# A change to a kernel

A Trainium2 kernel in raw Bass. Each change is traced through the code before it is run; then its result is given, and at the end why.

## The inputs

From the reference program:

~~~python
D_MODEL = 1024
BATCH = 1
SEQ = 256
DEPTH = 2
N_MIXERS = 2
N_META = 16
GRID_W = 64
NA_KH = 8
NA_KW = 16
NA_HEADS = 16
NA_HEAD_DIM = D_MODEL // NA_HEADS
DA_HEADS = 8
DA_HEAD_DIM = D_MODEL // (2 * DA_HEADS)
T5_BUCKETS = 32
T5_MAX_DIST = 128
Q_BLOCK = 128
D_FF = int(math.ceil(8 * D_MODEL / 3 / 128)) * 128
FFN_RES = 0.5
RMS_EPS = 1e-6
N_A_LAYERS = (DEPTH + 1) // 2
N_B_LAYERS = DEPTH // 2
DEPTH_2 = 1
D_MIX = D_MODEL
D_POOL = D_MIX // 2
D_LRU = D_MIX - D_POOL
POOL_WINDOWS = (2, 4, 8, 16)
N_POOL_GROUPS = len(POOL_WINDOWS)
POOL_GROUP_WIDTH = D_POOL // N_POOL_GROUPS
LRU_HEADS = 8
LRU_BLOCK = D_LRU // LRU_HEADS
CONV_WIDTH = 4
LRU_C = 8.0
D_FF_2 = 4 * D_MODEL
PLE_DIM = 256
D_IN_PROJ = D_POOL + D_LRU + D_LRU
DEPTH_3 = 1
D_MIX_3 = D_MODEL
CONV_CH = D_MIX_3 // 2
CONV_GROUPS = 8
CONV_K = 3
N_HEADS = 8
N_KV_HEADS = 2
HEAD_DIM = 64
ATTN_WIDTH = N_HEADS * HEAD_DIM
KV_WIDTH = N_KV_HEADS * HEAD_DIM
IN_WIDTH = 3 * CONV_CH + ATTN_WIDTH + 2 * KV_WIDTH
def setup_inputs(seed=0):
    out = dict(first_inputs(seed))
    for name, value in second_inputs(seed + 1).items():
        if name != "x":
            out[name + "_2"] = value
    for name, value in third_inputs(seed + 2).items():
        if name != "x":
            out[name + "_3"] = value
    return out
def setup_inputs(seed=0):
    import zlib
    import numpy as np
    out = dict(_drawn_inputs(seed))
    spreads = {}
    factors = {'da_subln_g': 3.508,
     'pool_b_2': 8.0,
     'pool_scale_2': 3.65,
     'conv_b_2': 6.313,
     'gate_a_b_2': 35.149,
     'gate_x_b_2': 8.0,
     'norm_ple_g_2': 8.0,
     'b_ple_gate_2': 34.911,
     'q_norm_g_3': 6.002,
     'k_norm_g_3': 7.578,
     'sinks_3': 48.939,
     'attn_out_g_3': 2.676,
     'conv_out_g_3': 2.82}
    for name, (base, spread) in spreads.items():
        noise = np.random.default_rng([zlib.crc32(name.encode()), seed]).standard_normal(out[name].shape)
        drawn = base * np.exp(spread * noise) if base else spread * noise
        out[name] = jnp.asarray(drawn.astype(out[name].dtype))
    for name, factor in factors.items():
        out[name] = (out[name] * factor).astype(out[name].dtype)
    return out
~~~

## The kernel

This version passes the check below. Parts that the changes do not touch are left out, as marked.

~~~python
import math
from contextlib import ExitStack, contextmanager
import numpy as np
import concourse.bass as bass
from concourse import mybir
F32 = mybir.dt.float32
F32R = mybir.dt.float32r
U32 = mybir.dt.uint32
ALU = mybir.AluOpType
ACT = mybir.ActivationFunctionType
AX = mybir.AxisListType.X
P = 128
D = 1024
DC = D // P
SEQ = 256
META = 16
T1 = SEQ + META
F = 2816
FC = F // P
F2 = 4096
F2C = F2 // P
NH = 16
GRID_W, ROWS = 64, 4
NA_KH, NA_KW = 8, 16
DH = 8
WH = 8
BUCKETS = 32
REL1 = 2 * T1 - 1
REL3 = 3 * P - 1
EPS = 1e-6
LAMBDA_INIT = 0.8 - 0.6 * math.exp(-0.3)
NEG = -1e30
SLOTS = 4
SLOT = 1024
STRIP = META + 2 * P + META + P
BLOCK = 256
TOPK = 16
PER_HEAD = 26
EXPERTS = P * P
PH = 8
ROWS_RING = 8
COLS = {}
# ... lines 43 to 52 left out
NCOL = _n
# ... lines 54 to 56 left out
        self.w, self.blocks, self.cols, self.width = w, blocks, cols, width
# ... lines 58 to 70 left out
    def loops(self):
        out = []
        if self.peeled:
            out.append((0, self.peeled, 1))
        rest = self.blocks - self.peeled - self.tail
        if rest:
            assert rest % self.body == 0
            turns = rest // self.body
            if turns > 1:
                assert self.body * len(self.kunits) % SLOTS == 0
            out.append((self.peeled, self.body, turns))
        if self.tail:
            out.append((self.blocks - self.tail, self.tail, 1))
        return out
@contextmanager
def turns_of(eng, turns):
    if turns == 1:
        yield 0
    else:
        with eng.Fori(0, turns) as i:
            yield i
def program(nc, dram, out):
    ctx = ExitStack()
    def sb(name, shape, dt=F32):
        return ctx.enter_context(nc.sbuf_tensor(name, shape, dt))
    def sem(name):
        return ctx.enter_context(nc.semaphore(name))
    def tenants(*lots):
        out = []
        for lot in lots[:-1]:
            with ExitStack() as stay:
                out.append([stay.enter_context(nc.sbuf_tensor(*t)) for t in lot])
        out.append([sb(*t) for t in lots[-1]])
        return out
    h = sb("h", [P, DC, T1])
    xh = sb("xh", [P, DC, T1], F32R)
    xl = sb("xl", [P, DC, T1], F32R)
    sq = sb("sq", [P, DC, T1])
    br = sb("br", [P, DC, T1])
# ... lines 110 to 119 left out
    pt = sb("pt", [P, 2, 3, P])
# ... lines 121 to 141 left out
    hid1 = [t[:, 0:FC * T1].rearrange("p (c t) -> p c t", t=T1) for t in (hidh, hidl)]
    hid2 = [t[:, :].rearrange("p (c t) -> p c t", t=SEQ) for t in (hidh, hidl)]
# ... lines 144 to 154 left out
    psum = ctx.enter_context(nc.psum_tensor("psum", [P, 8, 512], F32))
    bank = [psum[:, n, :] for n in range(8)]
# ... lines 157 to 160 left out
    xh_ready = sem("xh_ready")
    hid_f = sem("hid_f")
    hid_hi = sem("hid_hi")
    hid_lo = sem("hid_lo")
# ... lines 165 to 167 left out
    act_evac = sem("act_evac")
# ... lines 169 to 171 left out
    h_ready = sem("h_ready")
# ... lines 173 to 175 left out
    xn_ready = sem("xn_ready")
    dve_step = sem("dve_step")
# ... lines 178 to 195 left out
    pt_copied = sem("pt_copied")
    o_ready = sem("o_ready")
    o_taken = sem("o_taken")
# ... lines 199 to 223 left out
    L = {}
    order = []
    def layer(name, x):
        L[name] = x
        order.append(name)
    def layers(l, k):
        layer(f"gu{l}{k}", Layer(dram[f"gu{l}{k}"], FC, [4, 4], width=T1, body=4, peeled=2, paired=True))
        layer(f"dn{l}{k}", Layer(dram[f"dn{l}{k}"], 4, [4, 4, 4, 4, 3, 3], width=T1, body=2, peeled=0))
# ... lines 232 to 256 left out
        x.u0, x.h0, x.e0, x.a0 = len(units), hh, e, a
        for _ in range(x.blocks):
# ... lines 259 to 271 left out
    def by(i, per, value):
        return value if i is None else i * per + value
    def stream_layer(sp, x):
        nk = len(x.kunits)
        for b0, nb, turns in x.loops():
# ... lines 277 to 291 left out
    def act_split(act, n, i=None, per=0):
        width, number = units[n]
        if number is None:
            return
        act.wait_ge(landed[n % SLOTS], by(i, per * 16 // SLOTS, 16 * (n // SLOTS + 1)))
        if n >= SLOTS:
            act.wait_ge(unit_done, by(i, per, n - SLOTS + 1))
        act.activation(wh[:, n % SLOTS, 0:width], raw[:, n % SLOTS, 0:width], ACT.Copy).then_inc(hi_done, 1)
    def dve_split(v, n, i=None, per=0):
        width, number = units[n]
        if number is None:
            return
        v.wait_ge(hi_done, by(i, per, number + 1))
        v.tensor_tensor(wl[:, n % SLOTS, 0:width], raw[:, n % SLOTS, 0:width],
                        wh[:, n % SLOTS, 0:width].bitcast(F32), ALU.subtract).then_inc(split_done, 1)
    def walk(eng, x, split, tasks=None, after=None, unroll=False):
        nk = len(x.kunits)
        loops = [(b, 1, 1) for b in range(x.blocks)] if unroll else x.loops()
        for b0, nb, turns in loops:
            with turns_of(eng, turns) as i:
                i = i if turns > 1 else None
                for b in range(nb):
# ... lines 314 to 322 left out
                    if after is not None:
                        after(b0 + b, i, nb)
    def product_block(pe, x, b, off, nb, i, rhs, banks, before_k=None, before_tile=None, out_ap=None):
        nk = len(x.kunits)
        for j, (k0, kn) in enumerate(x.kunits):
            n = x.u0 + (off + b) * nk + j
            s = n % SLOTS
            if x.raw:
                pe.wait_ge(landed[s], by(i, nb * nk // SLOTS * 16, 16 * (n // SLOTS + 1)))
            else:
                pe.wait_ge(split_done, by(i, nb * nk, units[n][1] + 1))
            for m in range(x.tiles):
                if j == 0 and before_tile is not None:
                    before_tile(m)
                for k in range(kn):
                    if before_k is not None and m == 0:
                        before_k(k0 + k)
                    dst = out_ap(m) if out_ap is not None else bank[banks[m]][:, 0:x.width]
                    first, last = k0 + k == 0, k0 + k == x.k - 1
                    w_ = slice(k * x.cols + m * P, k * x.cols + (m + 1) * P)
                    if x.raw:
                        mm = pe.matmul(dst, raw[:, s, w_], rhs(k0 + k), start=first, stop=last)
                    else:
                        xh_, xl_ = rhs(k0 + k)
                        pe.matmul(dst, wh[:, s, w_], xh_, start=first, stop=False)
                        pe.matmul(dst, wh[:, s, w_], xl_, start=False, stop=False)
                        mm = pe.matmul(dst, wl[:, s, w_], xh_, start=False, stop=last)
                if m == x.tiles - 1:
                    mm.then_inc(unit_done, 1)
                elif j == nk - 1 and x.halves:
                    mm.then_inc(half_done, 1)
    def xn(width):
        return lambda k: (xh[:, k, 0:width], xl[:, k, 0:width])
    def product(pe, x, rhs, before_k=None, taken=None, taken0=None):
        taken = evac_done if taken is None else taken
        taken0 = x.e0 if taken0 is None else taken0
        for b0, nb, turns in x.loops():
            with turns_of(pe, turns) as i:
                for b in range(nb):
                    def before_tile(m, b=b):
                        n = 2 * (b0 + b - 2) + m + 1
                        if turns > 1:
                            pe.wait_ge(taken, i * (2 * nb) + (taken0 + n))
                        elif b0 + b >= 2:
                            pe.wait_ge(taken, taken0 + n)
                    product_block(pe, x, b, b0, nb, i if turns > 1 else None, rhs,
                                  [2 * ((b0 + b) % 2), 2 * ((b0 + b) % 2) + 1],
                                  before_k if (b0 + b == 0 and turns == 1) else None, before_tile)
    def gate_up(pe, x):
        for b0, nb, turns in x.loops():
            with turns_of(pe, turns) as i:
                for b in range(nb):
                    up = b % 2
                    def before_tile(m, b=b, up=up):
                        n = 2 * ((b0 + b) // 2 - 1) + m + 1
                        if b0 + b >= 2:
                            base = (x.e0 if up else x.a0) + n
                            pe.wait_ge(evac_done if up else act_evac, base if turns == 1 else i * nb + base)
                    def before_k(k):
                        pe.wait_ge(xn_ready, seq_pe["xn"] + k + 1)
                    product_block(pe, x, b, b0, nb, i if turns > 1 else None, xn(x.width),
                                  [2 * up, 2 * up + 1], before_k if b0 + b == 0 else None, before_tile)
        seq_pe["xn"] += DC
    seq_pe = {"xn": 0, "sq": 0, "hid": 0}
    def pe_norm(pe, width, n=DC):
        for c in range(n):
            seq_pe["sq"] += 1
            pe.wait_ge(sq_ready, seq_pe["sq"])
            mm = pe.matmul(bank[4][:, 0:width], ones[:], sq[:, c, 0:width], start=(c == 0), stop=(c == n - 1))
        mm.then_inc(ss_ready, 1)
    def pe_xn(pe):
        def wait(k):
            pe.wait_ge(xn_ready, seq_pe["xn"] + k + 1)
        return wait
    def pe_ffn(pe, l, k):
        gate_up(pe, L[f"gu{l}{k}"])
        x, g = L[f"dn{l}{k}"], L[f"gu{l}{k}"]
        seq_pe["hid"] += FC
        pe.wait_ge(hid_lo, seq_pe["hid"])
        product(pe, x, lambda c: (hid1[0][:, c, :], hid1[1][:, c, :]))
    def span(n):
        return slice(META + n * P, META + (n + 1) * P) if n < 2 else slice(0, META)
    def wd(n):
        return P if n < 2 else META
    def pe_values(pe, src, ntok, nchunk, first):
        for j in range(ntok):
            if j >= 2:
                pe.wait_ge(vt_copied, first + j - 1)
            for c in range(nchunk):
                b = bank[4 + 2 * (j % 2) + c // 4]
                mm = pe.transpose(b[0:wd(j), (c % 4) * P:(c % 4 + 1) * P], src(c)[:, span(j)], ident[:])
            mm.then_inc(vt_turned, 1)
    def pe_attention(pe, items):
        def scores(n):
            if n >= 2:
                pe.wait_ge(logit_ready, att0["pe"] + n - 1)
            items[n]["scores"](pe, n).then_inc(s_ready, 1)
        N = len(items)
        scores(0)
        scores(1)
        for n in range(N):
            it = items[n]
            pe.wait_ge(p_ready, att0["pe"] + n + 1)
            if n >= 2:
                pe.wait_ge(pt_copied, att0["pe"] + n - 1)
            for j, c0, rows in it["keys"]:
                mm = pe.transpose(bank[4 + n % 2][0:rows, j * P:j * P + it["q"]],
                                  pr[0:it["q"], n % 2, 0, c0:c0 + rows], ident[0:it["q"], 0:it["q"]])
            mm.then_inc(pt_ready, 1)
            if n + 2 < N:
                scores(n + 2)
            pe.wait_ge(pt_copied, att0["pe"] + n + 1)
            if n >= 2:
                pe.wait_ge(o_taken, att0["pe"] + n - 1)
            ks = it["keys"]
            for a_, (j, _, rows) in enumerate(ks):
                mm = pe.matmul(it["out"](bank[6 + n % 2]), it["v"](j, rows), pt[0:rows, n % 2, j, 0:it["q"]],
                               start=(a_ == 0), stop=(a_ == len(ks) - 1))
            mm.then_inc(o_ready, 1)
        att0["pe"] += N
    att0 = {"pe": 0, "act": 0, "dve": 0}
    GRID_KEYS = [(0, META, P), (1, META + P, P), (2, 0, META)]
    DAB0 = [P, 0, META + P]
    def na_items():
        items = []
        for hd in range(NH):
            c, r = hd // 2, 64 * (hd % 2)
            for i in range(2):
                def scores(pe, n, c=c, r=r, i=i):
                    return pe.matmul(bank[n % 2][:, 0:T1], qkv[r:r + 64, c, span(i)], qkv[r:r + 64, 8 + c, :],
                                     start=True, stop=True)
                items.append(dict(
                    q=P, scores=scores, maps=1, keys=GRID_KEYS, width=T1,
                    bias=bias[:, i, hd, :], init=NEG,
                    v=lambda j, rows, hd=hd: vt[0:rows, j, hd * 64:hd * 64 + 64],
                    out=lambda b, r=r: b[r:r + 64, 0:P], rows=(r, r + 64), dst=att[r:r + 64, c, span(i)]))
        return items
    def da_items():
        items = []
        for hd in range(DH):
            for i in range(3):
                def scores(pe, n, hd=hd, i=i):
                    for s in range(2):
                        mm = pe.matmul(bank[2 * (n % 2) + s][0:wd(i), 0:T1], qkv[64 * s:64 * s + 64, hd, span(i)],
                                       qkv[64 * s:64 * s + 64, 8 + hd, :], start=True, stop=True)
                    return mm
                items.append(dict(
                    q=wd(i), scores=scores, maps=2, keys=GRID_KEYS, width=T1,
                    bias=dab[0:wd(i), hd, DAB0[i]:DAB0[i] + T1], init=NEG,
                    v=lambda j, rows, hd=hd: vt[0:rows, j, hd * P:hd * P + P],
                    out=lambda b, i=i: b[:, 0:wd(i)], rows=(0, P), dst=att[:, hd, span(i)]))
        return items
    def wa_items():
        items = []
# ... lines 477 to 481 left out
                def scores(pe, n, hd=hd, r=r, kv=kv, i=i, nk=nk):
                    return pe.matmul(bank[n % 2][:, 0:nk], w2[r:r + 64, 12 + hd // 2, i * P:(i + 1) * P],
                                     w2[r:r + 64, 16 + kv, 0:nk], start=True, stop=True)
# ... lines 485 to 491 left out
    def act_attention(act, items):
        base = att0["act"]
        def copy(n):
            act.wait_ge(pt_ready, base + n + 1)
            it = items[n]
            ks, q = it["keys"], it["q"]
            full = [j for j, _, rows in ks if rows == P]
            src = bank[4 + n % 2][:, 0:len(full) * P].rearrange("p (j q) -> p j q", q=P)[:, :, 0:q]
            ins = act.copy(pt[:, n % 2, 0:len(full), 0:q], src)
            if len(full) < len(ks):
                ins = act.copy(pt[0:META, n % 2, 2, 0:q], bank[4 + n % 2][0:META, 2 * P:2 * P + q])
            ins.then_inc(pt_copied, 1)
        for n, it in enumerate(items):
            act.wait_ge(logit_ready, base + n + 1)
# ... lines 506 to 509 left out
            if "sink" in it:
                ins = act.activation(stat[:, n % 2, 3:4], sinks[:, it["sink"]:it["sink"] + 1], ACT.Exp,
                                     bias=stat[:, n % 2, 0:1])
            ins.then_inc(exp_done, 1)
            if n >= 1:
                copy(n - 1)
        copy(len(items) - 1)
        att0["act"] += len(items)
    step = {"dve": 0, "act": 0}
    def did(ins):
        step["dve"] += 1
        return ins.then_inc(dve_step, 1)
    def settle(v):
        v.wait_ge(dve_step, step["dve"])
    def adid(ins):
        step["act"] += 1
        return ins.then_inc(act_step, 1)
    def asettle(act):
        act.wait_ge(act_step, step["act"])
    def dve_attention(v, items):
        base = att0["dve"]
        def finish(n):
            it, b = items[n], n % 2
            q, w = it["q"], it["width"]
            v.wait_ge(exp_done, base + n + 1)
            st = stat[0:q, b]
            if "sink" in it:
                did(v.tensor_tensor(st[:, 2:3], st[:, 2:3], st[:, 3:4], ALU.add))
                settle(v)
            m = it["maps"]
            did(v.reciprocal(st[:, 4:4 + m], st[:, 2:2 + m]))
            settle(v)
            if m == 1:
                v.tensor_scalar(pr[0:q, b, 0, 0:w], pr[0:q, b, 0, 0:w], st[:, 4:5], None,
                                ALU.mult).then_inc(p_ready, 1)
            else:
                did(v.tensor_tensor(st[:, 5:6], st[:, 5:6], small[0:q, 3:4], ALU.mult))
                did(v.tensor_scalar(pr[0:q, b, 0, 0:w], pr[0:q, b, 0, 0:w], st[:, 4:5], None, ALU.mult))
                settle(v)
                v.scalar_tensor_tensor(out=pr[0:q, b, 0, 0:w], in0=pr[0:q, b, 1, 0:w], scalar=st[:, 5:6],
                                       in1=pr[0:q, b, 0, 0:w], op0=ALU.mult, op1=ALU.add).then_inc(p_ready, 1)
        def take(n):
            it = items[n]
            v.wait_ge(o_ready, base + n + 1)
            v.tensor_copy(it["dst"], it["out"](bank[6 + n % 2])).then_inc(o_taken, 1)
        for n, it in enumerate(items):
            b, q, w = n % 2, it["q"], it["width"]
            v.wait_ge(s_ready, base + n + 1)
            if n >= 2:
                v.wait_ge(pt_ready, base + n - 1)
            for s in range(it["maps"]):
                sbank = bank[(n % 2) * it["maps"] + s]
                did(v.tensor_tensor_reduce(pr[0:q, b, s, 0:w], sbank[0:q, 0:w], it["bias"], 1.0, it["init"],
                                           ALU.add, ALU.max, stat[0:q, b, 6 + s:7 + s]))
            settle(v)
            v.tensor_scalar(stat[0:q, b, 0:it["maps"]], stat[0:q, b, 6:6 + it["maps"]], -1.0, None,
                            ALU.mult).then_inc(logit_ready, 1)
            if n >= 1:
                finish(n - 1)
            if n >= 2:
                take(n - 2)
        finish(len(items) - 1)
        take(len(items) - 2)
        take(len(items) - 1)
        att0["dve"] += len(items)
    def col(name, c=0, n=1):
        return cols[:, COLS[name][0] + c:COLS[name][0] + c + n]
    def ng(l, k):
        return lambda c: col("norm_g", (l * 6 + k) * DC + c)
    def tile_waits(v, x, b0, b, m, nb, turns, i):
        nk = len(x.kunits)
        if m == 0 and x.halves:
            base = x.h0 + b0 + b + 1
            v.wait_ge(half_done, base if turns == 1 else i * nb + base)
        else:
            base = x.u0 + (b0 + b + 1) * nk
            v.wait_ge(unit_done, base if turns == 1 else i * (nb * nk) + base)
    def evacuate(v, x, body, unroll=False):
        def tasks(b, i, nb):
            for m in range(x.tiles):
                tile_waits(v, x, 0, b, m, nb, 1 if i is None else 2, i)
                t = x.tiles * b + m
                body(bank[2 * (b % 2) + m][:, 0:x.width], t, None if i is None else i * (nb * x.tiles) + t)
        walk(v, x, dve_split, tasks, unroll=unroll)
    def at(view, t, reg):
        if reg is None:
            return view[:, t, :]
        return view[:, bass.ds(reg, 1), :].rearrange("p a t -> p (a t)")
    def colat(name, t, reg):
        c0 = COLS[name][0]
        if reg is None:
            return cols[:, c0 + t:c0 + t + 1]
        return cols[:, bass.ds(reg + c0, 1)]
    seq = {"h": 0, "ss": 0, "rms": 0, "xf": 0, "hid": 0, "vhid": 0, "xh": 0}
    def act_square(act, c, src, width):
        act.activation(sq[:, c, 0:width], src, ACT.Square).then_inc(sq_ready, 1)
    def act_root(act, width):
        seq["ss"] += 1
        act.wait_ge(ss_ready, seq["ss"])
        act.activation(bank[5][:, 0:width], bank[4][:, 0:width], ACT.Sqrt, bias=eps[:],
                       scale=1.0 / D).then_inc(rms_ready, 1)
    def act_leading(act, src, wait, width, n=DC):
        for c in range(n):
            wait(c)
            act.activation(xh[:, c, 0:width], src(c), ACT.Copy).then_inc(xh_ready, 1)
    def hc(c, width):
        return h[:, c, :] if width == T1 else h[:, c, META:T1]
    def act_prenorm(act, width, squared=False, split=True):
        if not squared:
            for c in range(DC):
                seq["h"] += 1
                act.wait_ge(h_ready, seq["h"])
                act_square(act, c, hc(c, width), width)
        act_root(act, width)
        if split:
            seq["xf"] += DC
            act_leading(act, lambda c: br[:, c, 0:width],
                        lambda c: act.wait_ge(xf_ready, seq["xf"] - DC + c + 1), width)
    def act_squares_of(act, x, src):
        def tasks(b, i, nb):
            for t in (2 * b, 2 * b + 1):
                act.wait_ge(evac_done, x.e0 + t + 1)
                act_square(act, t, src(t), x.width)
        walk(act, x, act_split, tasks, unroll=True)
    def act_postnorm(act, x):
        act_squares_of(act, x, lambda c: br[:, c, 0:x.width])
        act_root(act, x.width)
    def act_ffn(act, l, k):
        x = L[f"gu{l}{k}"]
        hid0 = seq["hid"]
        def tasks(b, i, nb):
            for m in range(2):
                t = b // 2 * 2 + m
                if b % 2 == 0:
                    tile_waits(act, x, 0, b, m, nb, 1 if i is None else 2, i)
                    if i is not None or hid0 + t >= 4:
                        act.wait_ge(hid_lo, by(i, nb, max(hid0 + t - 3, 1)))
                    act.activation(sil[:, t % 4, 0:x.width], bank[m][:, 0:x.width],
                                   ACT.Silu).then_inc(act_evac, 1)
                else:
                    act.wait_ge(evac_done, by(i, nb, x.e0 + t + 1))
                    act.activation(at(hid1[0], t, None if i is None else i * nb + t), sil[:, t % 4, 0:x.width],
                                   ACT.Copy).then_inc(hid_hi, 1)
        walk(act, x, act_split, tasks)
        seq["hid"] += FC
        act_postnorm(act, L[f"dn{l}{k}"])
    def dve_inverse(v, width):
        seq["rms"] += 1
        v.wait_ge(rms_ready, seq["rms"])
        did(v.reciprocal(bank[5][:, 0:width], bank[5][:, 0:width]))
        settle(v)
    def dve_rest(v, src, width, n=DC):
        for c in range(n):
            seq["xh"] += 1
            v.wait_ge(xh_ready, seq["xh"])
            v.tensor_tensor(xl[:, c, 0:width], src(c), xh[:, c, 0:width].bitcast(F32),
                            ALU.subtract).then_inc(xn_ready, 1)
    def dve_prenorm(v, g, width, dst=None, shift=None, signal=None):
        final = dst is not None
        dst = (lambda c: br[:, c, 0:width]) if dst is None else dst
        signal = xf_ready if signal is None else signal
        dve_inverse(v, width)
        for c in range(DC):
            ins = v.scalar_tensor_tensor(out=dst(c), in0=hc(c, width), scalar=g(c),
                                         in1=bank[5][:, 0:width], op0=ALU.mult, op1=ALU.mult)
            if shift is None:
                ins.then_inc(signal, 1)
            else:
                did(ins)
        if shift is not None:
            settle(v)
            for c in range(DC):
                v.tensor_scalar(dst(c), dst(c), shift(c), None, ALU.add).then_inc(signal, 1)
        if not final:
            dve_rest(v, dst, width)
    def dve_postnorm(v, g, width, res):
        dve_inverse(v, width)
        for c in range(DC):
            did(v.scalar_tensor_tensor(out=br[:, c, 0:width], in0=br[:, c, 0:width], scalar=g(c),
                                       in1=bank[5][:, 0:width], op0=ALU.mult, op1=ALU.mult))
        settle(v)
        for c in range(DC):
            v.scalar_tensor_tensor(out=h[:, c, 0:width], in0=br[:, c, 0:width], scalar=res,
                                   in1=h[:, c, 0:width], op0=ALU.mult, op1=ALU.add).then_inc(h_ready, 1)
    def dve_ffn(v, l, k):
        x = L[f"gu{l}{k}"]
        hid0 = seq["vhid"]
        def tasks(b, i, nb):
            if b % 2:
                for m in range(2):
                    t = b - 1 + m
                    v.wait_ge(act_evac, by(i, nb, x.a0 + t + 1))
                    tile_waits(v, x, 0, b, m, nb, 1 if i is None else 2, i)
                    v.tensor_tensor(sil[:, t % 4, 0:x.width], sil[:, t % 4, 0:x.width],
                                    bank[2 + m][:, 0:x.width], ALU.mult).then_inc(evac_done, 1)
        def after(b, i, nb):
            if b % 2:
                for m in range(2):
                    t = b - 1 + m
                    v.wait_ge(hid_hi, by(i, nb, hid0 + t + 1))
                    reg = None if i is None else i * nb + t
                    v.tensor_tensor(at(hid1[1], t, reg), sil[:, t % 4, 0:x.width],
                                    at(hid1[0], t, reg).bitcast(F32), ALU.subtract).then_inc(hid_lo, 1)
        walk(v, x, dve_split, tasks, after)
        seq["vhid"] += FC
        evacuate(v, L[f"dn{l}{k}"], lambda b, t, reg: v.tensor_copy(at(br, t, reg), b).then_inc(evac_done, 1),
                 unroll=True)
        dve_postnorm(v, ng(l, 1 if k == 0 else 5), T1, 0.5)
    gcount = {"pe": 0, "act": 0, "dve": 0}
    def act_group(act, srcs, group, wait):
        for n, s in enumerate(srcs):
            wait(n)
            act.activation(sq[:, n, 0:s.shape[-1]], s, ACT.Square).then_inc(gsq, 1)
        for n, s in enumerate(srcs):
            w = s.shape[-1]
            act.wait_ge(gss, gcount["act"] + n + 1)
            act.activation(sq[:, n, 0:w], bank[(4 + n) % 8][:, 0:w], ACT.Sqrt, bias=eps[:],
                           scale=1.0 / group).then_inc(grms, 1)
        gcount["act"] += len(srcs)
    def pe_group(pe, n_items, mat, width):
        for n in range(n_items):
            pe.wait_ge(gsq, gcount["pe"] + n + 1)
            pe.matmul(bank[(4 + n) % 8][:, 0:width], mat, sq[:, n, 0:width], start=True,
                      stop=True).then_inc(gss, 1)
        gcount["pe"] += n_items
    def dve_group(v, items):
        for n, (src, dst, g) in enumerate(items):
            v.wait_ge(grms, gcount["dve"] + n + 1)
            w = src.shape[-1]
            did(v.reciprocal(sq[:, n, 0:w], sq[:, n, 0:w]))
        settle(v)
        for n, (src, dst, g) in enumerate(items):
            w = src.shape[-1]
            v.scalar_tensor_tensor(out=dst, in0=src, scalar=g, in1=sq[:, n, 0:w], op0=ALU.mult,
                                   op1=ALU.mult).then_inc(g_done, 1)
        gcount["dve"] += len(items)
# ... lines 746 to 759 left out
    def _(sp):
        for name in order:
            stream_layer(sp, L[name])
        sp.wait_ge(out_ready, 1)
        sp.dma_start(out.rearrange("c p t -> p c t"), h[:, :, META:T1]).then_inc(stored, 16)
        sp.wait_ge(stored, 16)
    rel_d = dram["rel_scratch"]
    N_CONST = 13
    N_BIAS = 18
    @block.scalar
    def _(act):
# ... lines 771 to 781 left out
        for dst, src in loads:
# ... lines 783 to 793 left out
        seq["xf"] += DC
        act_leading(act, lambda c: br[:, c, :], lambda c: act.wait_ge(xf_ready, c + 1), T1)
        R = REL1 + REL3
        def skewed(dst, offset, width):
            return act.dma_start(dst, bass.AP(tensor=rel_d.tensor, offset=offset,
                                              ap=[[8 * R - 1, P], [R, 8], [1, width]]))
# ... lines 800 to 817 left out
        act_attention(act, na_items())
        act.wait_ge(logit_ready, att0["act"] + 1)
        act.activation(pr[0:META, 0, 0, 0:256], pr[0:META, 0, 0, 0:256], ACT.Exp).then_inc(exp_done, 1)
        act.wait_ge(pt_ready, att0["act"] + 1)
        act.copy(pt[0:META, 0, 0:2, :].rearrange("p a b -> p (a b)"), bank[4][0:META, 0:256]).then_inc(pt_copied, 1)
        att0["act"] += 1
        act_leading(act, lambda c: att[:, c, :],
                    lambda c: act.wait_ge(o_taken, att0["act"]) if c == 0 else None, T1)
        act_postnorm(act, L["o0"])
        act_prenorm(act, T1)
# ... lines 828 to 835 left out
        for dst, src in ((poolw, dram["poolw"]), (gatew[:, 0], dram["gate_a"]), (gatew[:, 1], dram["gate_x"]),
                         (pT, dram["pT"]), (invc, bc(dram["invc"], [[0, P], [SEQ, 4], [1, SEQ]]))):
            act.dma_start(dst, src).then_inc(late_in, 16)
        act_group(act, [att[:, c, :] for c in range(DC)], P,
                  lambda n: act.wait_ge(o_taken, att0["act"]) if n == 0 else None)
        act_leading(act, lambda c: att[:, c, :], lambda c: act.wait_ge(g_done, c + 1), T1)
        act_postnorm(act, L["o1"])
# ... lines 843 to 877 left out
        def up2(b, i, nb):
            for t in (2 * b, 2 * b + 1):
                act.wait_ge(evac_done, by(i, 2 * nb, x.e0 + t + 1))
                act.activation(sil[:, t % 4, 0:SEQ], sil[:, t % 4, 0:SEQ], ACT.Square).then_inc(hid_f, 1)
            for t in (2 * b, 2 * b + 1):
                act.wait_ge(hid_f, by(i, 2 * nb, t + 1))
                act.activation(at(hid2[0], t, None if i is None else i * (2 * nb) + t), sil[:, t % 4, 0:SEQ],
                               ACT.Copy).then_inc(hid_hi, 1)
# ... lines 886 to 891 left out
        def gate2(b, i, nb):
            for m in range(2):
                tile_waits(act, x, 0, b, m, nb, 1, None)
                t = 2 * b + m
                act.activation(br[:, t, 0:SEQ], bank[2 * (b % 2) + m][:, 0:SEQ], ACT.Sigmoid,
                               bias=col("b_ple_gate_2", t)).then_inc(act_evac, 1)
        walk(act, x, act_split, gate2)
        act.activation(cond[:], cond[:], ACT.Silu).then_inc(mod_in, 1)
# ... lines 900 to 910 left out
        act_group(act, [br[:, c, 0:SEQ] for c in range(4)], 64,
                  lambda n: act.wait_ge(o_taken, att0["act"]) if n == 0 else None)
        act_leading(act, lambda c: br[:, (c + 4) % DC, 0:SEQ],
                    lambda c: act.wait_ge(g_done, DC + 6 + c + 1), SEQ)
# ... lines 915 to 931 left out
    def _(pe):
# ... lines 933 to 947 left out
        items = na_items()
# ... lines 949 to 953 left out
        mm.then_inc(s_ready, 1)
        pe.wait_ge(p_ready, att0["pe"] + 1)
        for hd in range(NH):
            mm = pe.transpose(bank[4][0:META, hd * META:(hd + 1) * META], pr[0:META, 0, 0, hd * META:(hd + 1) * META],
                              ident[0:META, 0:META])
        mm.then_inc(pt_ready, 1)
        pe.wait_ge(pt_copied, att0["pe"] + 1)
        pe.wait_ge(o_taken, att0["pe"])
        ptm = pt[0:META, 0, 0:2, :].rearrange("p a b -> p (a b)")
        for hd in range(NH):
            c, r = hd // 2, 64 * (hd % 2)
            mm = pe.matmul(bank[6][r:r + 64, c * META:(c + 1) * META], vt[0:META, 2, hd * 64:hd * 64 + 64],
                           ptm[:, hd * META:(hd + 1) * META], start=True, stop=True)
        mm.then_inc(o_ready, 1)
        att0["pe"] += 1
        product(pe, L["o0"], xn(T1), pe_xn(pe))
        seq_pe["xn"] += DC
        pe_norm(pe, T1)
        pe_norm(pe, T1)
# ... lines 973 to 977 left out
        pe_norm(pe, T1)
        product(pe, L["qkv1"], xn(T1), pe_xn(pe))
        seq_pe["xn"] += DC
        pe.wait_ge(evac_done, L["o1"].e0)
        pe_values(pe, lambda c: qkv[:, 16 + c, :], 3, DC, 3)
        pe.wait_ge(vt_copied, 6)
        pe_attention(pe, da_items())
        pe_group(pe, DC, ones[:], T1)
        product(pe, L["o1"], xn(T1), pe_xn(pe))
        seq_pe["xn"] += DC
        pe_norm(pe, T1)
        pe_norm(pe, T1)
        pe_ffn(pe, 1, 1)
        pe_norm(pe, T1)
        pe_norm(pe, SEQ)
        product(pe, L["in2"], xn(SEQ), pe_xn(pe))
        seq_pe["xn"] += DC
        product(pe, L["proj2"], xn(SEQ), pe_xn(pe))
        seq_pe["xn"] += 2
        pe.wait_ge(evac_done, L["out2"].e0)
        for g in range(2):
            for c in range(4):
                pe.wait_ge(mix_in, c + 1)
                pe.matmul(bank[4 * g + c][:, 0:SEQ], gatew[:, g, c, :], w2[:, c, :], start=True,
                          stop=True).then_inc(mix_out, 1)
        for g in range(4):
            pe.wait_ge(mix_in, 4 + g + 1)
            pe.wait_ge(lru_a, 2 + g)
            pe.matmul(bank[g][:, 0:SEQ], poolw[:, g, :], w2[:, 4 + g, :], start=True, stop=True).then_inc(mix_out, 1)
        product(pe, L["out2"], xn(SEQ), pe_xn(pe))
        seq_pe["xn"] += DC
        pe_norm(pe, SEQ)
        product(pe, L["up2"], xn(SEQ), pe_xn(pe))
        seq_pe["xn"] += DC
        seq_pe["hid"] += F2C
        pe.wait_ge(hid_lo, seq_pe["hid"])
        product(pe, L["dn2"], lambda k: (hid2[0][:, k, :], hid2[1][:, k, :]))
        pe_norm(pe, SEQ)
        product(pe, L["gate2"], xn(SEQ), pe_xn(pe), taken=act_evac, taken0=L["gate2"].a0)
        seq_pe["xn"] += DC
        x = L["ada"]
        pe.wait_ge(mod_in, 1)
        with pe.Fori(0, 6) as i:
            for b in range(4):
                product_block(pe, x, b, 0, 4, i, lambda k: cond[:, k:k + 1], None,
                              out_ap=lambda m, b=b: bank[6 + m][:, bass.ds(i * 8 + 2 * b, 1)])
        pe_norm(pe, SEQ)
        pe_norm(pe, SEQ)
        product(pe, L["in3"], xn(SEQ), pe_xn(pe))
        x = L["v3"]
        pe.wait_ge(evac_done, x.e0 - 1)
        product_block(pe, x, 0, 0, 1, None, xn(SEQ), [2])
        seq_pe["xn"] += DC
        pe_group(pe, 6, halves[:], SEQ)
        pe_group(pe, 4, halves[:], SEQ)
        pe.wait_ge(evac_done, x.e0 + 1)
        pe.wait_ge(grms, gcount["pe"])
        for j in range(2):
            mm = pe.transpose(bank[4][:, j * P:(j + 1) * P], w2[:, 18, j * P:(j + 1) * P], ident[:])
        mm.then_inc(vt_turned, 1)
        pe.wait_ge(vt_copied, 7)
        pe.wait_ge(g_done, DC + 6)
        pe_attention(pe, wa_items())
        pe_group(pe, 4, halves[:], SEQ)
        product(pe, L["out3"], xn(SEQ), pe_xn(pe))
        seq_pe["xn"] += DC
        pe_norm(pe, SEQ)
        product(pe, L["wq3"], xn(SEQ), pe_xn(pe))
        seq_pe["xn"] += DC
        x = L["wq3"]
        pe.wait_ge(evac_done, x.e0 + 16)
# ... lines 1049 to 1051 left out
        for n in range(2 * PH):
            i, hd = n // PH, n % PH
            if n % 2 == 0 and n >= 8:
                pe.wait_ge(tok_copied, n // 2 - 3)
            for ab in range(2):
# ... lines 1057 to 1091 left out
    def _(v):
# ... lines 1093 to 1100 left out
        for n in range(2):
            ins = v.tensor_tensor_reduce(lamv[:, 2 * n, :], lamv[:, 2 * n, :], lamv[:, 2 * n + 1, :], 1.0, 0.0,
                                         ALU.mult, ALU.add, small[:, n:n + 1])
        ins.then_inc(lam_in, 1)
        for n in range(SLOTS):
            dve_split(v, n)
# ... lines 1107 to 1109 left out
        def qkv_evac(name):
            def body(b, t, reg):
                v.tensor_scalar(at(qkv, t, reg), b, colat(name, t, reg), colat("qkv_scale", t, reg), ALU.add,
                                ALU.mult).then_inc(evac_done, 1)
            return body
        def values(first):
            for j in range(3):
                v.wait_ge(vt_turned, first + j + 1)
                for b in range(2):
                    ins = v.tensor_copy(vt[0:wd(j), j, b * 512:(b + 1) * 512], bank[4 + 2 * (j % 2) + b][0:wd(j), :])
                ins.then_inc(vt_copied, 1)
        evacuate(v, L["qkv0"], qkv_evac("na_b_qkv"))
        values(0)
# ... lines 1123 to 1134 left out
        settle(v)
        v.tensor_tensor(lg, lg, st.unsqueeze(2).to_broadcast([META, NH, META]), ALU.subtract).then_inc(logit_ready, 1)
        v.wait_ge(exp_done, base + 1)
        did(v.tensor_reduce(st, lg, AX, ALU.add))
# ... lines 1139 to 1141 left out
        v.tensor_tensor(lg, lg, st.unsqueeze(2).to_broadcast([META, NH, META]), ALU.mult).then_inc(p_ready, 1)
        v.wait_ge(o_ready, base + 1)
        v.tensor_copy(att[:, :, 0:META], bank[6][:, 0:DC * META].rearrange("p (c m) -> p c m", m=META)).then_inc(o_taken, 1)
        att0["dve"] += 1
        dve_rest(v, lambda c: att[:, c, :], T1)
        evacuate(v, L["o0"], lambda b, t, reg: v.tensor_scalar(
            br[:, t, :], b, col("na_b_o", t), None, ALU.add).then_inc(evac_done, 1))
        dve_postnorm(v, ng(0, 3), T1, 1.0)
        dve_prenorm(v, ng(0, 4), T1)
# ... lines 1151 to 1165 left out
        dve_rest(v, lambda c: att[:, c, :], T1)
        evacuate(v, L["o1"], lambda b, t, reg: v.tensor_copy(br[:, t, :], b).then_inc(evac_done, 1))
        dve_postnorm(v, ng(1, 3), T1, 1.0)
        dve_prenorm(v, ng(1, 4), T1)
        dve_ffn(v, 1, 1)
        dve_prenorm(v, lambda c: col("norm_mix_g_2", c), SEQ)
        def in2(b, t, reg):
            dst = att[:, t, META:T1] if t < 8 else w2[:, t, :]
            v.tensor_copy(dst, b).then_inc(evac_done, 1)
# ... lines 1175 to 1178 left out
        for k in range(4):
            settle(v)
            for c in range(4):
# ... lines 1182 to 1185 left out
                else:
                    ins = v.scalar_tensor_tensor(out=w2[:, c, :], in0=src, scalar=w_, in1=w2[:, c, :],
                                                 op0=ALU.mult, op1=ALU.add)
                    if k == 3:
                        ins.then_inc(mix_in, 1)
                    else:
                        did(ins)
# ... lines 1193 to 1208 left out
        did(v.scalar_tensor_tensor(out=p_, in0=p_, scalar=1.0, in1=s_, op0=ALU.add, op1=ALU.mult))
        did(v.tensor_scalar(t_, col("lru_L_2", 0, 4), 0.0, None, ALU.min))
        settle(v)
        did(v.scalar_tensor_tensor(out=t_, in0=p_, scalar=-2.0, in1=t_, op0=ALU.mult, op1=ALU.add))
# ... lines 1213 to 1216 left out
        src = att
        lo = 0
        for n in range(4):
# ... lines 1220 to 1226 left out
            settle(v)
            v.tensor_tensor(w2[:, 4 + n, :], w2[:, 4 + n, :], att[:, n, META:T1], ALU.subtract).then_inc(mix_in, 1)
            src = dst
        v.wait_ge(lru_a, 17)
# ... lines 1231 to 1254 left out
        def residual(b, t, reg):
            v.tensor_tensor(h[:, t, META:T1], b, h[:, t, META:T1], ALU.add).then_inc(evac_done, 1)
# ... lines 1257 to 1260 left out
        def relu(b, i, nb):
            for m in range(2):
                t = 2 * b + m
                tile_waits(v, x, 0, b, m, nb, 1 if i is None else 2, i)
                v.wait_ge(hid_lo, by(i, 2 * nb, hid0 + t - 3))
                v.tensor_scalar(sil[:, t % 4, 0:SEQ], bank[2 * (b % 2) + m][:, 0:SEQ], 0.0, None,
                                ALU.max).then_inc(evac_done, 1)
        def rest_of_square(b, i, nb):
            for t in (2 * b, 2 * b + 1):
                v.wait_ge(hid_hi, by(i, 2 * nb, hid0 + t + 1))
                reg = None if i is None else i * (2 * nb) + t
                v.tensor_tensor(at(hid2[1], t, reg), sil[:, t % 4, 0:SEQ], at(hid2[0], t, reg).bitcast(F32),
                                ALU.subtract).then_inc(hid_lo, 1)
        walk(v, x, dve_split, relu, rest_of_square)
        seq["vhid"] += F2C
# ... lines 1276 to 1278 left out
        def gated(b, i, nb):
            for c in (2 * b, 2 * b + 1):
                v.wait_ge(act_evac, x.a0 + c + 1)
                did(v.tensor_tensor(br[:, c, 0:SEQ], br[:, c, 0:SEQ], proj[:, c, :], ALU.mult))
            settle(v)
            for c in (2 * b, 2 * b + 1):
                v.tensor_tensor(h[:, c, META:T1], h[:, c, META:T1], br[:, c, 0:SEQ], ALU.add).then_inc(h_ready, 1)
        walk(v, x, dve_split, gated)
        dve_prenorm(v, lambda c: col("norm_final_g_2", c), SEQ, dst=lambda c: h[:, c, META:T1], signal=h_ready)
# ... lines 1288 to 1292 left out
        did(v.scalar_tensor_tensor(out=gmod[:, 0:8], in0=mod[:, 8:16], scalar=1.0, in1=col("norm1_g_3", 0, 8),
                                   op0=ALU.add, op1=ALU.mult))
        did(v.scalar_tensor_tensor(out=gmod[:, 8:16], in0=mod[:, 32:40], scalar=1.0, in1=col("norm2_g_3", 0, 8),
                                   op0=ALU.add, op1=ALU.mult))
# ... lines 1297 to 1303 left out
        def v3(b, i, nb):
            tile_waits(v, x, 0, 0, 0, 1, 1, None)
            v.tensor_copy(w2[:, 18, :], bank[2][:, 0:SEQ]).then_inc(evac_done, 1)
# ... lines 1307 to 1324 left out
        for c in range(4):
            v.tensor_tensor(br[:, 4 + c, 0:SEQ], br[:, 4 + c, 0:SEQ], w2[:, c, :], ALU.mult).then_inc(mix_in, 1)
        v.wait_ge(mix_in, 20)
        dve_group(v, [(br[:, 4 + c, 0:SEQ], br[:, 4 + c, 0:SEQ], col("conv_out_g_3", c)) for c in range(4)])
# ... lines 1329 to 1353 left out
        for i in range(2):
# ... lines 1355 to 1357 left out
            with v.Fori(0, PH) as j:
                local = {"n": 0}
                def dd(ins):
                    local["n"] += 1
                    return ins.then_inc(dve_step, 1)
                def ss(alone=False):
                    v.wait_ge(dve_step, j * PER_HEAD + (start + local["n"]))
                    if alone:
                        v.sem_inc(dve_passed, 1)
# ... lines 1367 to 1430 left out
            for b in range(2):
                ins = v.tensor_copy(vt[:, 0, b * 512:(b + 1) * 512], bank[b][:])
            ins.then_inc(tok_copied, 1)
            v.wait_ge(tok_turned, PH + 2 + 2 * i)
            for c in range(DC):
                ins = v.scalar_tensor_tensor(
                    out=h[:, c, span(i)], in0=bank[2 + c // 4][:, (c % 4) * P:(c % 4 + 1) * P],
                    scalar=mod[:, 40 + c:41 + c], in1=h[:, c, span(i)], op0=ALU.mult, op1=ALU.add)
            ins.then_inc(tok_copied if i == 0 else out_ready, 1)
    @block.gpsimd
    def _(pool):
# ... lines 1442 to 1444 left out
        for i in range(2):
            for f in range(2):
                if f == 1:
                    pool.wait_ge(pool_step, n)
                for hd in range(NH):
# ... lines 1450 to 1452 left out
                    ins = pool.tensor_tensor(g, g, m_, ALU.mult if f == 0 else ALU.add)
                    ins.then_inc(pool_step if (i, f, hd) != (1, 1, NH - 1) else na_bias, 1)
        n -= 1
        names = (dram["peer_u"], dram["peer_v"])
# ... lines 1457 to 1491 left out
def t5_bucket_both(rel):
    n = abs(rel)
    half = BUCKETS // 2
    if n < 8:
        b = n
    else:
        b = 8
        while b < half - 1 and n * n >= 64 * 2 ** (b + 1 - 8):
            b += 1
    return b + (half if rel > 0 else 0)
def t5_bucket_causal(dist):
    if dist < 16:
        return dist
    b = 16
    while b < BUCKETS - 1 and dist ** 16 >= 16 ** 16 * 8 ** (b + 1 - 16):
        b += 1
    return b
# ... lines 1509 to 1533 left out
def blocks_of(w, cols=BLOCK):
    k, n = w.shape
    return np.ascontiguousarray(w.reshape(k // P, P, n // cols, cols).transpose(2, 1, 0, 3)).reshape(n // cols, P, -1)
def columns(v):
    return np.asarray(v).reshape(-1, P).T
# ... lines 1539 to 1587 left out
def kernel(**inputs):
    import concourse.bacc as bacc
    from concourse.bass_utils import run_bass_kernel_spmd
    arrays = lay_out({k: np.asarray(v) for k, v in inputs.items()})
    nc = bacc.Bacc("TRN2", target_bir_lowering=False, num_devices=1)
    dram = {k: nc.dram_tensor(f"in_{k}", v.shape, F32, kind="ExternalInput").ap() for k, v in arrays.items()}
    dram["rel_scratch"] = nc.dram_tensor("rel_scratch", (P, 8, REL1 + REL3), F32).ap()
    out = nc.dram_tensor("out_h", (DC, P, SEQ), F32, kind="ExternalOutput").ap()
    program(nc, dram, out)
    r = run_bass_kernel_spmd(nc, [{f"in_{k}": v for k, v in arrays.items()}], core_ids=[0])
    y = r.results[0]["out_h"]
    return np.ascontiguousarray(y.reshape(D, SEQ).T).reshape(1, SEQ, D)
~~~

## The check

Each version is built for the chip and then run in the instruction-level simulator with its race detector on. The run must end, and the outputs must be finite and agree with the reference within bounds. A version can fail by a data race, a semaphore race, a deadlock, NaN or inf, wrong values, a read of memory that it has not written, or a refusal by the build. The simulator fills memory that was never written with NaN and refuses most reads of bytes that still belong to an earlier tile.

## Change 1, to the kernel above

~~~diff
--- before.py
+++ after.py
@@ -367,7 +367,7 @@
                             pe.wait_ge(taken, taken0 + n)
                     product_block(pe, x, b, b0, nb, i if turns > 1 else None, rhs,
                                   [2 * ((b0 + b) % 2), 2 * ((b0 + b) % 2) + 1],
-                                  before_k if (b0 + b == 0 and turns == 1) else None, before_tile)
+                                  before_k if b0 + b == 0 else None, before_tile)
     def gate_up(pe, x):
         for b0, nb, turns in x.loops():
             with turns_of(pe, turns) as i:
@@ -394,12 +394,16 @@
         def wait(k):
             pe.wait_ge(xn_ready, seq_pe["xn"] + k + 1)
         return wait
+    def pe_hid(pe, n):
+        def wait(k):
+            pe.wait_ge(hid_lo, seq_pe["hid"] - n + k + 1)
+        return wait
     def pe_ffn(pe, l, k):
         gate_up(pe, L[f"gu{l}{k}"])
         x, g = L[f"dn{l}{k}"], L[f"gu{l}{k}"]
         seq_pe["hid"] += FC
-        pe.wait_ge(hid_lo, seq_pe["hid"])
-        product(pe, x, lambda c: (hid1[0][:, c, :], hid1[1][:, c, :]))
+        pe.wait_ge(act_evac, g.a0 + FC)
+        product(pe, x, lambda c: (hid1[0][:, c, :], hid1[1][:, c, :]), pe_hid(pe, FC))
     def span(n):
         return slice(META + n * P, META + (n + 1) * P) if n < 2 else slice(0, META)
     def wd(n):
@@ -417,6 +421,16 @@
             if n >= 2:
                 pe.wait_ge(logit_ready, att0["pe"] + n - 1)
             items[n]["scores"](pe, n).then_inc(s_ready, 1)
+        def values(n):
+            it = items[n]
+            pe.wait_ge(pt_copied, att0["pe"] + n + 1)
+            if n >= 2:
+                pe.wait_ge(o_taken, att0["pe"] + n - 1)
+            ks = it["keys"]
+            for a_, (j, _, rows) in enumerate(ks):
+                mm = pe.matmul(it["out"](bank[6 + n % 2]), it["v"](j, rows), pt[0:rows, n % 2, j, 0:it["q"]],
+                               start=(a_ == 0), stop=(a_ == len(ks) - 1))
+            mm.then_inc(o_ready, 1)
         N = len(items)
         scores(0)
         scores(1)
@@ -431,14 +445,9 @@
             mm.then_inc(pt_ready, 1)
             if n + 2 < N:
                 scores(n + 2)
-            pe.wait_ge(pt_copied, att0["pe"] + n + 1)
-            if n >= 2:
-                pe.wait_ge(o_taken, att0["pe"] + n - 1)
-            ks = it["keys"]
-            for a_, (j, _, rows) in enumerate(ks):
-                mm = pe.matmul(it["out"](bank[6 + n % 2]), it["v"](j, rows), pt[0:rows, n % 2, j, 0:it["q"]],
-                               start=(a_ == 0), stop=(a_ == len(ks) - 1))
-            mm.then_inc(o_ready, 1)
+            if n >= 1:
+                values(n - 1)
+        values(N - 1)
         att0["pe"] += N
     att0 = {"pe": 0, "act": 0, "dve": 0}
     GRID_KEYS = [(0, META, P), (1, META + P, P), (2, 0, META)]
@@ -566,11 +575,11 @@
                             ALU.mult).then_inc(logit_ready, 1)
             if n >= 1:
                 finish(n - 1)
-            if n >= 2:
-                take(n - 2)
+            if n >= 3:
+                take(n - 3)
         finish(len(items) - 1)
-        take(len(items) - 2)
-        take(len(items) - 1)
+        for n in range(len(items) - 3, len(items)):
+            take(n)
         att0["dve"] += len(items)
     def col(name, c=0, n=1):
         return cols[:, COLS[name][0] + c:COLS[name][0] + c + n]
@@ -662,35 +671,44 @@
         for c in range(n):
             seq["xh"] += 1
             v.wait_ge(xh_ready, seq["xh"])
-            v.tensor_tensor(xl[:, c, 0:width], src(c), xh[:, c, 0:width].bitcast(F32),
-                            ALU.subtract).then_inc(xn_ready, 1)
+            one_rest(v, src, c, width)
+    def one_rest(v, src, c, width):
+        v.tensor_tensor(xl[:, c, 0:width], src(c), xh[:, c, 0:width].bitcast(F32),
+                        ALU.subtract).then_inc(xn_ready, 1)
+    LAG = 2
     def dve_prenorm(v, g, width, dst=None, shift=None, signal=None):
         final = dst is not None
         dst = (lambda c: br[:, c, 0:width]) if dst is None else dst
         signal = xf_ready if signal is None else signal
         dve_inverse(v, width)
-        for c in range(DC):
-            ins = v.scalar_tensor_tensor(out=dst(c), in0=hc(c, width), scalar=g(c),
-                                         in1=bank[5][:, 0:width], op0=ALU.mult, op1=ALU.mult)
-            if shift is None:
-                ins.then_inc(signal, 1)
-            else:
-                did(ins)
-        if shift is not None:
-            settle(v)
-            for c in range(DC):
-                v.tensor_scalar(dst(c), dst(c), shift(c), None, ALU.add).then_inc(signal, 1)
-        if not final:
-            dve_rest(v, dst, width)
+        for c in range(DC + 2 * LAG):
+            if c < DC:
+                ins = v.scalar_tensor_tensor(out=dst(c), in0=hc(c, width), scalar=g(c),
+                                             in1=bank[5][:, 0:width], op0=ALU.mult, op1=ALU.mult)
+                if shift is None:
+                    ins.then_inc(signal, 1)
+                else:
+                    did(ins)
+                    scaled = step["dve"]
+            e = c - 1
+            if shift is not None and 0 <= e < DC:
+                v.wait_ge(dve_step, scaled - (1 if c < DC else 0))
+                v.tensor_scalar(dst(e), dst(e), shift(e), None, ALU.add).then_inc(signal, 1)
+            r = c - LAG - (0 if shift is None else 1)
+            if 0 <= r < DC and not final:
+                seq["xh"] += 1
+                v.wait_ge(xh_ready, seq["xh"])
+                one_rest(v, dst, r, width)
     def dve_postnorm(v, g, width, res):
         dve_inverse(v, width)
-        for c in range(DC):
-            did(v.scalar_tensor_tensor(out=br[:, c, 0:width], in0=br[:, c, 0:width], scalar=g(c),
-                                       in1=bank[5][:, 0:width], op0=ALU.mult, op1=ALU.mult))
-        settle(v)
-        for c in range(DC):
-            v.scalar_tensor_tensor(out=h[:, c, 0:width], in0=br[:, c, 0:width], scalar=res,
-                                   in1=h[:, c, 0:width], op0=ALU.mult, op1=ALU.add).then_inc(h_ready, 1)
+        for c in range(DC + 1):
+            if c < DC:
+                did(v.scalar_tensor_tensor(out=br[:, c, 0:width], in0=br[:, c, 0:width], scalar=g(c),
+                                           in1=bank[5][:, 0:width], op0=ALU.mult, op1=ALU.mult))
+            if c:
+                v.wait_ge(dve_step, step["dve"] - (1 if c < DC else 0))
+                v.scalar_tensor_tensor(out=h[:, c - 1, 0:width], in0=br[:, c - 1, 0:width], scalar=res,
+                                       in1=h[:, c - 1, 0:width], op0=ALU.mult, op1=ALU.add).then_inc(h_ready, 1)
     def dve_ffn(v, l, k):
         x = L[f"gu{l}{k}"]
         hid0 = seq["vhid"]
@@ -1010,8 +1028,7 @@
         product(pe, L["up2"], xn(SEQ), pe_xn(pe))
         seq_pe["xn"] += DC
         seq_pe["hid"] += F2C
-        pe.wait_ge(hid_lo, seq_pe["hid"])
-        product(pe, L["dn2"], lambda k: (hid2[0][:, k, :], hid2[1][:, k, :]))
+        product(pe, L["dn2"], lambda k: (hid2[0][:, k, :], hid2[1][:, k, :]), pe_hid(pe, F2C))
         pe_norm(pe, SEQ)
         product(pe, L["gate2"], xn(SEQ), pe_xn(pe), taken=act_evac, taken0=L["gate2"].a0)
         seq_pe["xn"] += DC
~~~

### Trace

1. The hunks in order.
   - `product` passes `before_k` to block 0 even when `turns > 1`.
   - `pe_hid` is new. `pe_ffn` drops the full `hid_lo` wait, adds `act_evac >= g.a0 + FC`, and waits `hid_lo` chunk by chunk. It touches banks 0-3 and hid1.
   - `pe_attention` moves the value matmul of item n-1 behind transposes n and scores n+2. It touches pt, banks 4-7, `pt_copied`, `o_taken` and `o_ready`.
   - `dve_attention` takes n-3 instead of n-2.
   - `dve_rest` is split into `one_rest`. `dve_prenorm` interleaves scale, shift and rest over 12 trips, touching br, xl, bank 5, `dve_step`, `xh_ready` and `xn_ready`.
   - `dve_postnorm` interleaves scaling and the h update.
   - dn2 drops the full `hid_lo` wait for `pe_hid(pe, F2C)`.

2. `before_k` inside a hardware loop. The targets `seq_pe["xn"] + k + 1` and `seq_pe["hid"] - n + k + 1` are constants fixed when the code is emitted. Later turns meet counts already reached. Block 0 with m=0 visits every k, so m=1 and later blocks follow waits for all chunks. `hid` is advanced before the call, so for dn the targets run base+1 to base+22, one per chunk.

3. Does `hid_lo >= base+k+1` cover both halves of chunk k? DVE waits `hid_hi` for t and then writes `at(hid1[1], t, reg)` with `.then_inc(hid_lo, 1)`, tiles in order. Both the high write by ScalarE and the low write are therefore complete. hid2 has the same chain in `rest_of_square`.

4. Which readers of banks 0-3 did the removed wait cover in dn? Gate tiles 20 and 21 sit in banks 0 and 1 and are read by Silu, which increments `act_evac`; the new wait for `g.a0 + 22` covers both. Up tiles 20 and 21 sit in banks 2 and 3. dn has 4 blocks, body 2, peeled 0, so 2 turns. Block 1 waits `evac_done >= e0 - 1` for m=0, which means tile 20 is consumed, and `e0` for m=1, which means tile 21. On turn 1 the added 4 gives e0+1 and e0+2 for block 2, its own block 0. All four banks are ordered.

5. Can dn now deadlock? dn units 0..3 need ring slots released by gu units only. Unit 4 needs dn unit 0, whose chunks 0..3 depend on `hid_lo` from gu work. The exact lookahead in `walk` is left out. With four slots, a split made during gu can reach at most dn unit 3, so no gu-side signal sits behind dn unit 0. No cycle shows.

6. dn2 has no `act_evac` wait. Its predecessor up2 has 32 tiles in 16 blocks: tiles 28, 29 in banks 0, 1 and tiles 30, 31 in banks 2, 3. All are evacuated by DVE's `relu`, counted on `evac_done`. If block 0 of dn2 is looped, `before_tile` waits e0-3 (tile 28 taken), then e0-2 (tile 29). Block 1 waits e0-1 and e0, covering tiles 30 and 31. If dn2 were peeled, `elif b0 + b >= 2` would give no wait for blocks 0 and 1, and a chunk wait for tile 0 alone would not protect bank 0. The `Layer` line for dn2 is left out. The printed sibling dn has `peeled=0`, but that does not settle dn2, so this remains a reservation.

7. Attention, PE order. Iteration 0: transposes 0, scores 2. Iteration 1: transposes 1, scores 3, values 0. Iteration 2: transposes 2, scores 4, values 1. After the loop comes values N-1. Could ScalarE overwrite pt[n%2] before values n-2 has read it? `copy(n)` waits `pt_ready` n+1, raised by transposes n, and values n-2 was issued in iteration n-1. The Trainium skill (TensorE page) says matmuls start and complete in program order, so the read is over. Bank 4+n%2 is reused only after `pt_copied >= base+n-1`, that is copy n-2.

8. Output banks. `values(n)` waits `o_taken >= base+n-1`, so take n-2 has emptied bank 6+n%2. DVE takes 0 at trip 3, take N-4 at trip N-1, then N-3, N-2 and N-1 in the tail. Every item is taken once, and the item counts 32, 24 and 16 exceed 3.

9. Cycle test at item 10. PE iteration 10 needs p_ready for 10, from DVE trip 11's finish(10). Trip 11 needs `pt_ready` of transposes 9, scores 11 issued in PE iteration 9, and before them take(7) in trip 10, whose values(7) ran in PE iteration 8. values(9), in PE iteration 10, needs take(7) and copy(9). ScalarE makes copy(9) in its trip 10 after logits 10, which need only transposes 8. Everything points backwards. The tail take(N-3) needs values N-3 from iteration N-2. No deadlock here.

10. Code after na_items. The meta transposes write bank 4, which copy(30) read; values(30) waited for that copy. pt parity 0 was last read by values(30), issued before those transposes. Bank 6 is guarded by `pe.wait_ge(o_taken, att0["pe"])`. For da, `act_group` starts after all of `o_taken`, so the group matmuls in banks 4-7 and 0-3 follow it.

11. `dve_prenorm`, no shift. Trips 0 and 1 scale; trip 2 scales 2 and makes rest 0; trip 9 makes rest 7; trips 10 and 11 do nothing. Rest r waits for `xh_ready`, whose producer waits on `xf_ready` r+1, already issued. That chain also orders the read of br behind DVE's own write.

12. With shift. At c=1, `scaled - 1` is the count after scale 0, so shift 0 is safe in place; at c=7 it covers scale 6; at c=8, `scaled` covers scale 7. Rest r=c-3 spans trips 3 to 10, inside 12. `step["dve"]` grows by 8 as before, so the later `PER_HEAD` arithmetic does not move. When `final` holds, rest is skipped and signals still number 8.

13. Early `xn_ready` lets PE begin while DVE reads bank 5. The following products write banks 0-3, so no bank collision results. xl's previous reader finished before `ss_ready`, hence before `rms_ready`.

14. `dve_postnorm`. At c=1 the wait is step-1, scale 0 done; at c=8 it is the full step. h_ready now arrives early and ScalarE starts squares. sq's former PE reads ended before `ss_ready`. Bank 4 was read by the root before `rms_ready`. Does the next root overwrite bank 5 too soon? It needs all eight squares, so h update 7, which waited for scale 7. Closed.

15. Forecast: no certain fault appears. The riskiest access is dn2's first write to banks 0 and 1 while `relu` may still read tiles 28 and 29. For a looped dn2 it is closed by `pe.wait_ge(taken, i * (2 * nb) + (taken0 + n))`. An unseen peeled dn2 would make it a data race. The version is expected to pass.

Verdict before the run: it passes the check (chance of passing: 77 in 100).

### Result

The version passed the check.

## Why change 1 passed

A near version failed with a data race:

~~~text
PsumBankConflict: PSUM bank conflict (core 0): PE WRITE(psum) and the earlier Activation READ(psum) both use PSUM bank 0, partitions 0-31, and nothing orders them: the earlier instruction is Activation instruction #119 and engine PE is only synchronized with Activation instructions through #118.
Prior Instruction I-1737 : ACT Activation wait:S[hid_lo]>=R[Activation_tmp_1684] out=[dt.float32@sil_set:[[1088, 128], [1, 272]]] in=[dt.float32@psum_set:[[4096, 128], [1, 272]], 0, 1, 0] func=ActivationFunctionType.Silu  update:S[act_evac]++1
[cut]
~~~

From that version to this one:

~~~diff
--- before.py
+++ after.py
@@ -403,4 +403,5 @@
         x, g = L[f"dn{l}{k}"], L[f"gu{l}{k}"]
         seq_pe["hid"] += FC
+        pe.wait_ge(act_evac, g.a0 + FC)
         product(pe, x, lambda c: (hid1[0][:, c, :], hid1[1][:, c, :]), pe_hid(pe, FC))
     def span(n):
~~~

The weakest place is the start of the down product in `pe_ffn`. The old `pe.wait_ge(hid_lo, seq_pe["hid"])` ordered two things: the hid1 chunks and, through them, every reader of banks 0-3. `pe_hid` keeps only the first; before chunk 0 it asks for one tile's `hid_lo`.

In block 0 `before_tile` waits `evac_done` at `x.e0 - 3` and `x.e0 - 2`, so up tiles 18 and 19 are taken. That proves nothing about the Silu of gate tiles 20 and 21, which read banks 0 and 1. `pe.wait_ge(act_evac, g.a0 + FC)` counts all 22 Silus and closes both banks.

The near version lacks only this line. Its message names an Activation Silu reading bank 0 and updating `act_evac`, at instruction #119, with PE synchronized through #118. That is likely tile 20; the PE write, likely the first down matmul, is not named.

The deciding rule, given by the message and the Trainium skill's PSUM page, is that two engines on one bank and quadrant must be ordered. Banks 2 and 3 are held by block 1's waits at `x.e0 - 1` and `x.e0`. The attention shift holds because `values(n)` still waits for `pt_copied` and `o_taken`, and because values n-2 is still issued before transposes n, whose `pt_ready` `copy(n)` waits for.

On a chip. No chip run of this version is shown, and a pass in the simulator leaves that open.

The trace in hindsight. The forecast was right. Step 4 decided it: it named gate tiles 20 and 21 in banks 0 and 1 and closed them with the new `act_evac` wait, which is the race of the near version.

Step 2 is too strong for m=1. In `product_block` the tile loop runs inside the unit loop, so m=1 of a unit follows the waits for the chunks of that unit and the earlier ones, not for all chunks. Those are the only chunks it has read so far, so the order holds; later blocks do follow all the waits.

Step 9 is false in "logits 10, which need only transposes 8". DVE trip 10 also waits `s_ready` for scores 10, issued in PE iteration 8, and follows trip 9 with its take(6). All of these come before values(9) in iteration 10, so no cycle arises.

Step 5 rested on the left-out lookahead in `walk`, and step 6 on dn2's left-out `Layer` line. The pass settles both for the simulated run: no deadlock and no reported race on dn2's first bank writes. By step 6, it also speaks for a looped dn2.

To carry over. When one full wait before a matmul product is split into per-chunk waits, list every reader of the product's first PSUM banks that the full wait also ordered, and find or add for each a wait that covers its last read, directly or through another engine.
